# A change to a kernel

A Trainium2 kernel in raw Bass. Each change is traced through the code before it is run; then its result is given, and at the end why.

## The inputs

From the reference program:

~~~python
D_MODEL = 1024
BATCH = 1
SEQ = 256
DEPTH = 2
POOL_WINDOWS = (2, 4, 8, 16)
POOL_WIDTH = 512
POOL_GROUP = POOL_WIDTH // len(POOL_WINDOWS)
N_HEADS = 8
HEAD_DIM = 64
ATTN_WIDTH = N_HEADS * HEAD_DIM
MOBA_BLOCK = 256
MOBA_TOP_K = 3
Q_CHUNK = 64
ROPE_THETA = 10000.0
N_BRANCH = 2
IN_WIDTH = POOL_WIDTH + 3 * ATTN_WIDTH + N_BRANCH * D_MODEL
D_FF = 2816
EPS = 1e-6
NEG = -1e30
GRID_W = 64
NA_HEADS = 8
NA_HEAD_DIM = 64
NA_WIN_ROWS = 8
NA_WIN_COLS = 16
NA_W = NA_HEADS * NA_HEAD_DIM
RET_HEADS = 4
RET_QK_DIM = 128
RET_V_DIM = 256
RET_CHUNK = 128
RET_QK_W = RET_HEADS * RET_QK_DIM
RET_V_W = RET_HEADS * RET_V_DIM
ROPE_BASE = 10000.0
IN_SIZES = (NA_W, NA_W, NA_W, RET_QK_W, RET_QK_W, RET_V_W, RET_V_W, D_MODEL, D_MODEL)
IN_SPLITS = tuple(int(s) for s in np.cumsum(IN_SIZES)[:-1])
D_IN = int(sum(IN_SIZES))
CONV_W = 3
PLE_DIM = 256
LN_EPS = 1e-5
GN_EPS = 1e-6
DEEPNORM_ALPHA = (2.0 * DEPTH) ** 0.25
DEEPNORM_BETA = (8.0 * DEPTH) ** -0.25
def setup_inputs(seed=0):
    out = dict(first_inputs(seed))
    for name, value in second_inputs(seed + 1).items():
        if name != "x":
            out[name + "_2"] = value
    return out
def setup_inputs(seed=0):
    import zlib
    import numpy as np
    out = dict(_drawn_inputs(seed))
    spreads = {}
    factors = {'q_norm': 4.513,
     'k_norm': 4.336,
     'na_rpb_2': 59.161,
     'ret_decay_f_2': 24.512,
     'ret_decay_b_2': 24.624,
     'w_branch_a_2': 2.713,
     'conv_b_2': 8.0}
    for name, (base, spread) in spreads.items():
        noise = np.random.default_rng([zlib.crc32(name.encode()), seed]).standard_normal(out[name].shape)
        drawn = base * np.exp(spread * noise) if base else spread * noise
        out[name] = __import__('jax').numpy.asarray(drawn.astype(out[name].dtype))
    for name, factor in factors.items():
        out[name] = (out[name] * factor).astype(out[name].dtype)
    return out
~~~

## The kernel

This version passes the check below. Parts that the changes do not touch are left out, as marked.

~~~python
from contextlib import ExitStack
import numpy as np
import concourse.bass as bass
from concourse import mybir
F32 = mybir.dt.float32
F32R = mybir.dt.float32r
ACT = mybir.ActivationFunctionType
ALU = mybir.AluOpType
P = 128
T = 256
D = 1024
DT = D // P
TT = T // P
DEPTH = 2
# ... lines 15 to 17 left out
HALVES = HEADS // 2
WINDOWS = (2, 4, 8, 16)
POOL_EDGE = max(WINDOWS)
# ... lines 21 to 26 left out
ALPHA = (2.0 * DEPTH) ** 0.25
# ... lines 28 to 35 left out
MIX1 = 24
MIX2 = 42
# ... lines 38 to 44 stand in the diff
C_G1, C_B1, C_G2, C_B2, C_TAP, C_CONVB = 0, 8, 16, 24, 32, 32 + 3 * FT
C_LF = C_CONVB + FT
C_LB = C_LF + RET_HEADS
COLS2 = C_LB + RET_HEADS
K_IDENT, K_MEAN, K_HEAD = 0, P, 2 * P
# ... lines 50 to 57 left out
    def __init__(self, sem, hybrid, second=0, setup=0, between=0):
        self.sem = sem
        self.per = (hybrid, second)
        self.before = (setup, setup + DEPTH * hybrid + between)
class Place:
    def __init__(self, kind, layer):
        self.kind, self.layer = kind, layer
    def at(self, signal, n):
        return self.layer * signal.per[self.kind] + (signal.before[self.kind] + n)
# ... lines 67 to 69 left out
    for n, (kind, i) in enumerate((("A", 0), ("B", 0), ("A", 1), ("B", 1), ("D", 0))):
        step(kind, i, c0 + n, 0)
    with eng.Fori(0, PAIRS - 3) as turn:
        for n, (kind, lag) in enumerate((("A", 0), ("B", 0), ("D", 1))):
            step(kind, turn + (2 - lag), c0 + 5 + n, turn)
    for n, (kind, lag) in enumerate((("A", 0), ("B", 0), ("D", 1))):
        step(kind, PAIRS - 1 - lag, c0 + FFN_CHUNKS - 4 + n, 0)
    step("D", PAIRS - 1, c0 + FFN_CHUNKS - 1, 0)
def hybrid_and_neighbourhood_kernel(nc, xT, stream, cols1, cols2, pool_w, pT, rpb, consts, out):
    ctx = ExitStack()
    with ctx:
        def sb(name, shape, dt=F32):
            return ctx.enter_context(nc.sbuf_tensor(name, shape, dt))
        def sem(name):
            return ctx.enter_context(nc.semaphore(name))
        def signal(name, hybrid, second=0, setup=0, between=0):
            return Signal(sem(name), hybrid, second, setup, between)
# ... lines 87 to 90 left out
        in_parts = sb("in_parts", [P, 2, DT, T], F32R)
        in_hi, in_lo = in_parts[:, 0, :, :], in_parts[:, 1, :, :]
        att_hi = sb("att_hi", [P, HALVES, T], F32R)
        att_lo = sb("att_lo", [P, HALVES, T], F32R)
        br_parts = sb("br_parts", [P, 2, DT, T], F32R)
        br_hi, br_lo = br_parts[:, 0, :, :], br_parts[:, 1, :, :]
        hid_hi = sb("hid_hi", [P, 2, T], F32R)
        hid_lo = sb("hid_lo", [P, 2, T], F32R)
        ple_hi = sb("ple_hi", [P, 2, T], F32R)
        ple_lo = sb("ple_lo", [P, 2, T], F32R)
# ... lines 101 to 108 stand in the diff
        floor = sb("floor", [P, TT])
        k_floor = sb("k_floor", [P, TT])
        factor = sb("factor", [P, T])
        qk_var = sb("qk_var", [P, TT, 2 * HEADS])
        qk_rs = sb("qk_rs", [P, TT, 2 * HEADS])
        k_cols = sb("k_cols", [P, TT, 2 * P])
        stat = sb("stat", [P, 2, 8])
        group = sb("group", [P, 2, TT, 12])
        soft = sb("soft", [P, 2, TT, T])
        softT = sb("softT", [P, 2, TT, T])
# ... lines 119 to 125 left out
        area5 = sb("area5", [P, DT, T])
        work = area0
# ... lines 128 to 139 left out
        pool_both = area5[:, 0:4, :].rearrange("p a t -> p (a t)")
        pool_cur = area5[:, 4:6, :].rearrange("p a t -> p (a t)")
# ... lines 142 to 146 left out
        ple_out = area3
        ple_gate = area1
# ... lines 149 to 155 stand in the diff
        up_two = ctx.enter_context(nc.psum_tensor("up_two", [P, 2, 2, T], F32))
        banks += [gate_two[:, 0, :, :], gate_two[:, 1, :, :], up_two[:, 0, :, :], up_two[:, 1, :, :]]
# ... lines 158 to 169 left out
        mean_of = konst[:, K_MEAN:K_MEAN + P]
# ... lines 171 to 175 left out
        earlier = konst[:, K_DIST + TT * T:K_DIST + 2 * TT * T]
# ... lines 177 to 189 left out
        small_set = sem("small_set")
# ... lines 191 to 219 left out
        acc_done = signal("acc_done", 2 * (HALVES - 1), HALVES - 1)
# ... lines 221 to 246 left out
        merged_lo = signal("merged_lo", 4, 4)
# ... lines 248 to 277 left out
        ret_ready = signal("ret_ready", 0, RET_HEADS)
        ple_split_hi = signal("ple_split_hi", 0, 1)
# ... lines 280 to 290 stand in the diff
        ln_rstd = signal("ln_rstd", 0, 2)
        ln_scaled = signal("ln_scaled", 0, 2 * DT)
# ... lines 293 to 318 left out
        def _(pool):
            pool.memset(softT[:, 0, 0, :], 0.0).then_inc(warm_set, 1)
            pool.memset(eps6, EPS).then_inc(small_set, 1)
            pool.memset(eps5, LN_EPS).then_inc(small_set, 1)
            pool.memset(minus_half, -0.5).then_inc(small_set, 1)
# ... lines 324 to 329 stand in the diff
                                          if len(base.shape) > 2 else minus_half.broadcast_to([P, TT]), ALU.pow)
            def rest(out, whole, upper):
                return pool.tensor_tensor(out, whole, upper.bitcast(F32), ALU.subtract)
# ... lines 333 to 339 stand in the diff
                here = Place(0, layer)
                norm(here, 0)
# ... lines 342 to 351 left out
                for k in range(len(WINDOWS)):
# ... lines 353 to 356 left out
                    pool.tensor_tensor(sums[k % 2][:, k:4, back:T], src[:, k:4, back:T], src[:, k:4, 0:T - back],
                                       ALU.add).then_inc(pool_step.sem, 1)
# ... lines 359 to 361 left out
                for b in range(2):
                    first = sums[b][:, b:4:2, 0:POOL_EDGE]
                    pool.tensor_tensor(first, first, edge[:, b:4:2, :], ALU.mult).then_inc(pool_step.sem, 1)
                pool.wait_ge(pool_step.sem, here.at(pool_step, 10))
                for g in range(len(WINDOWS)):
                    pool.tensor_tensor(sums[g % 2][:, g, :], sums[g % 2][:, g, :],
                                       small[:, 3 + g:4 + g].broadcast_to([P, T]), ALU.mult).then_inc(pool_step.sem, 1)
# ... lines 369 to 373 left out
            def load_tables(l, n):
# ... lines 375 to 380 left out
                pool.tensor_tensor(rows, rows, masks, ALU.add).then_inc(bias_ready.sem, 1)
            pool.wait_ge(pool_y.sem, DEPTH)
            load_tables(0, 1)
            for layer in range(DEPTH):
# ... lines 385 to 388 left out
                for h in range(RET_HEADS):
                    pool.tensor_tensor(decays[:, h, :], later, cur[:, C_LF + h:C_LF + h + 1].broadcast_to([P, TT * T]),
                                       ALU.mult).then_inc(dist_step.sem, 1)
                    pool.tensor_tensor(backward[:, h, :], earlier, cur[:, C_LB + h:C_LB + h + 1].broadcast_to([P, TT * T]),
                                       ALU.mult).then_inc(dist_step.sem, 1)
# ... lines 394 to 408 left out
                rest(ple_lo[:, :, :], ple_in[:, :, :], ple_hi[:, :, :]).then_inc(ple_split.sem, 1)
# ... lines 410 to 416 left out
        def _(act):
# ... lines 418 to 420 left out
            def chunk_done(here, c, turn=0):
                act.wait_ge(w_used[c % SLOTS], here.uses(c, turn) + 1)
            def split_after(here, c, turn=0):
                split_hi(c % SLOTS, here.uses(c, turn) + 1)
# ... lines 425 to 484 left out
            def turn_halves(here, n, two):
# ... lines 486 to 488 left out
                for at in range(0, P, half):
                    other = at + half if at // half % 2 == 0 else at - half
                    act.dma_start(place[at:at + half], two[other:other + half]).then_inc(qk_turned[n % 2].sem, 16)
# ... lines 492 to 511 left out
            act.wait_ge(small_set, SMALL)
# ... lines 513 to 520 left out
            for layer in range(DEPTH):
# ... lines 522 to 527 left out
                for m in range(MIX1):
# ... lines 529 to 531 left out
                    if m < 4:
# ... lines 533 to 537 left out
                        act.activation(qk_sq[:, m % 2, :], flat(bank[:, :, :]), ACT.Square).then_inc(qk_sq_ready.sem, 1)
# ... lines 539 to 610 left out
            for layer in range(DEPTH):
# ... lines 612 to 617 left out
                def shifted_upper(n, col_b):
                    for k in range(DT):
                        act.wait_ge(ln_scaled.sem, here.at(ln_scaled, DT * n + k + 1))
                        act.activation(br_hi[:, k, :], work[:, k, :], ACT.Identity,
                                       bias=cur[:, col_b + k:col_b + k + 1]).then_inc(xs_hi.sem, 1)
                def shifted(n, col_b):
                    for k in range(DT):
# ... lines 625 to 637 stand in the diff
                        act.wait_ge(x_new.sem, here.at(x_new, 0))
                    bank = banks[4 + m % 2 if m < 38 else m - 34]
# ... lines 640 to 645 left out
                    elif m < 10:
                        two = ret_qk[:, 2 * (m - 6):2 * (m - 5), :]
                        act.activation(two, bank[:, :, :], ACT.Copy).then_inc(mix_evac.sem, 1)
# ... lines 649 to 682 left out
                    if 0 <= m - 18 < RET_HEADS:
                        h = m - 18
                        split_after(here, m)
# ... lines 686 to 688 left out
                    if m == 24:
                        act.wait_ge(ple_in_sem, (layer + 1) * 16)
                        act.activation(ple_hi[:, :, :], ple_in[:, :, :], ACT.Copy).then_inc(ple_split_hi.sem, 1)
                    if 28 <= m < 31:
                        split_after(here, m)
                        merged_upper(here, merged2, br_hi, m - 28)
# ... lines 695 to 703 stand in the diff
                            e = act.activation(ple_out[:, 2 * a:2 * a + 2, :], banks[4 + a][:, :, :], ACT.Copy)
                        e.then_inc(mix_evac.sem, 1)
                        variance(0)
                        shifted_upper(0, C_B1)
                    elif m == 37:
                        split_after(here, m)
# ... lines 710 to 712 left out
                        shifted(0, C_B1)
                    elif not 0 <= m - 18 < RET_HEADS:
                        split_after(here, m)
                def step(kind, i, c, turn):
# ... lines 717 to 719 left out
                    if kind == "A":
                        lower_half(up_gate, gate_two).then_inc(gate_part.sem, 1)
                        act.wait_ge(gate_sum.sem, here.at(gate_sum, i + 1))
                        for a in range(2):
                            mid = cur[:, bass.ds(i * 2 + (C_TAP + FT + a), 1)]
                            add = cur[:, bass.ds(i * 2 + (C_CONVB + a), 1)]
                            e = act.activation(glu_a[:, a, :], up_gate[:, a, :], ACT.Identity, bias=add, scale=mid)
                        e.then_inc(gate_act.sem, 1)
                    if kind == "B":
# ... lines 729 to 736 left out
                        for a in range(2):
                            mid = cur[:, bass.ds(i * 2 + (C_TAP + FT + FT // 2 + a), 1)]
                            add = cur[:, bass.ds(i * 2 + (C_CONVB + FT // 2 + a), 1)]
# ... lines 740 to 745 left out
                        if c == CHUNKS[1] - 3:
                            if layer < DEPTH - 1:
                                split_after(here, c, turn)
# ... lines 749 to 753 left out
                    elif c == CHUNKS[1] - 2:
                        if layer < DEPTH - 1:
                            chunk_done(here, c, turn)
                            split_after(here, c, turn)
# ... lines 758 to 764 stand in the diff
                shifted(1, C_B2)
        @block.vector
        def _(dve):
            def split_lo(s, uses):
                dve.wait_ge(hi_ready[s], uses + 1)
                dve.tensor_tensor(w_lo[:, s, :], raw[:, s, :], w_hi[:, s, :].bitcast(F32), ALU.subtract
                                  ).then_inc(lo_ready[s], 1)
            def chunk_done(here, c, turn=0):
                dve.wait_ge(w_used[c % SLOTS], here.uses(c, turn) + 1)
            def split_after(here, c, turn=0):
                split_lo(c % SLOTS, here.uses(c, turn) + 1)
# ... lines 776 to 783 left out
            def sum_squares(here, n):
                first = squares_of[n][:, 0:2, :]
                for j in range(1, HALVES):
# ... lines 787 to 789 left out
                    dve.tensor_tensor(first, first, squares_of[n][:, 2 * j:2 * j + 2, :], ALU.add).then_inc(sq_sum.sem, 1)
            def norm_factor(here, n):
                dve.wait_ge(rstd_ready.sem, here.at(rstd_ready, n + 1))
                dve.tensor_copy(factor[:, :], rstd_norms[n]).then_inc(factor_ready.sem, 1)
                dve.wait_ge(factor_ready.sem, here.at(factor_ready, n + 1))
            def merged_lower(here, j, merged, upper, lower):
                dve.wait_ge(merged_hi.sem, here.at(merged_hi, j + 1))
                rest(lower[:, 2 * j:2 * j + 2, :], merged[:, 2 * j:2 * j + 2, :], upper[:, 2 * j:2 * j + 2, :]
                     ).then_inc(merged_lo.sem, 1)
# ... lines 799 to 804 left out
            def ffn(here, c0, f, n_next, next_gains):
                final = c0 + FFN_CHUNKS - 1
                def scaled_gate(i):
                    dve.wait_ge(gate_sum.sem, here.at(gate_sum, i + (f * PAIRS + 1)))
                    dve.tensor_tensor(glu_a, glu_a, factors, ALU.mult).then_inc(gate_scaled.sem, 1)
                def scaled_up(i):
                    dve.wait_ge(up_sum.sem, here.at(up_sum, i + (f * PAIRS + 1)))
                    dve.tensor_tensor(glu_b, glu_b, factors, ALU.mult).then_inc(up_scaled.sem, 1)
                def product(i):
                    dve.wait_ge(up_scaled.sem, here.at(up_scaled, i + (f * PAIRS + 1)))
                    dve.wait_ge(gate_act.sem, here.at(gate_act, i + (f * PAIRS + 1)))
                    dve.tensor_tensor(hidden, glu_a, glu_b, ALU.mult).then_inc(prod_ready.sem, 1)
                def step(kind, i, c, turn):
# ... lines 818 to 846 left out
                    elif c == final:
                        for j in range(HALVES):
                            if j < HALVES - 1:
                                dve.wait_ge(acc_done.sem, here.at(acc_done, f * (HALVES - 1) + j + 1))
                            else:
                                chunk_done(here, c)
                            two = x[:, 2 * j:2 * j + 2, :]
                            dve.scalar_tensor_tensor(out=two, in0=banks[j][:, :, :], scalar=0.5, in1=two, op0=ALU.mult,
                                                     op1=ALU.add).then_inc(x_ready.sem, 1)
# ... lines 856 to 889 left out
            def turn_pairs(here, n, two, cos, sin):
# ... lines 891 to 893 left out
                dve.tensor_tensor(turned, turned, table(sin), ALU.mult).then_inc(qk_sin.sem, 1)
                dve.tensor_tensor(two, two, table(cos), ALU.mult).then_inc(qk_cos.sem, 1)
                dve.wait_ge(qk_sin.sem, here.at(qk_sin, n + 1))
                dve.wait_ge(qk_cos.sem, here.at(qk_cos, n + 1))
                dve.tensor_tensor(two, two, turned, ALU.add).then_inc(qk_ready.sem, 1)
# ... lines 899 to 912 left out
            for layer in range(DEPTH):
# ... lines 914 to 916 left out
                for m in range(MIX1):
# ... lines 918 to 926 left out
                    if 6 <= m < 16:
                        branch, j = (m - 8) // HALVES, (m - 8) % HALVES
                        out = u[:, 2 * (m - 6):2 * (m - 5), :] if m < 8 else gates1[branch][:, 2 * j:2 * j + 2, :]
                        dve.tensor_tensor(out, banks[4 + m % 2][:, :, :], factors, ALU.mult).then_inc(mix_scaled.sem, 1)
# ... lines 931 to 935 left out
                    if 3 <= m < 7:
                        p = m - 3
                        two = qk[:, 2 * p:2 * p + 2, :]
                        turn_pairs(here, p, two, K_COS1, K_SIN1)
                        if p >= 2:
                            dve.wait_ge(qk_ready.sem, here.at(qk_ready, p + 1))
                            dve.wait_ge(k_spread.sem, here.at(k_spread, p - 1))
                            dve.tensor_tensor(two, two, banks[p][:, :, :], ALU.mult).then_inc(k_normed.sem, 1)
# ... lines 944 to 980 left out
                    if m >= 20:
                        j = m - 20
                        two = x[:, 2 * j:2 * j + 2, :]
                        dve.tensor_tensor(two, two, banks[j][:, :, :], ALU.add).then_inc(x_ready.sem, 1)
# ... lines 985 to 996 left out
            dve.tensor_tensor(last[:, :, 0:RET_HEADS], steps[3][:, :, 0:RET_HEADS], steps[2][:, :, 0:RET_HEADS],
                              ALU.subtract).then_inc(decay_step, 1)
            dve.tensor_tensor(last[:, :, RET_HEADS:], steps[2][:, :, RET_HEADS:], steps[3][:, :, RET_HEADS:],
                              ALU.subtract).then_inc(decay_step, 1)
            dve.wait_ge(decay_step, 3)
            for layer in range(DEPTH):
# ... lines 1003 to 1020 stand in the diff
                        dve.scalar_tensor_tensor(out=br_lo[:, k, :], in0=work[:, k, :],
                                                 scalar=cur[:, col_b + k:col_b + k + 1],
                                                 in1=br_hi[:, k, :].bitcast(F32), op0=ALU.add, op1=ALU.subtract
# ... lines 1024 to 1029 stand in the diff
                        if lower and k >= 3:
                            shifted_lower(k - 3)
                    if lower:
                        for k in range(DT - 3, DT):
                            shifted_lower(k)
                for m in range(MIX2):
                    chunk_done(here, m)
# ... lines 1037 to 1054 left out
                    if 0 <= m - 18 < RET_HEADS:
# ... lines 1056 to 1058 left out
                        dve.tensor_tensor(gated, gated, banks[6][:, :, :], ALU.mult).then_inc(ret_y.sem, 1)
# ... lines 1060 to 1088 left out
                    if 28 <= m < 32:
# ... lines 1090 to 1093 left out
                        dve.tensor_tensor(part, part, banks[j % 2][:, :, :], ALU.mult).then_inc(branch_evac.sem, 1)
                        dve.wait_ge(branch_evac.sem, here.at(branch_evac, 3 + j))
                        dve.tensor_tensor(merged2[:, f:f + 2, :], merged2[:, f:f + 2, :], part, ALU.add
                                          ).then_inc(merged_ready.sem, 1)
                        if j >= 1:
# ... lines 1099 to 1110 stand in the diff
                        dve.wait_ge(mix_evac.sem, here.at(mix_evac, 29 + j))
                        dve.tensor_tensor(flat(two), flat(two), ple_gate[:, j % 2, :], ALU.mult).then_inc(ple_mul.sem, 1)
                        dve.wait_ge(ple_mul.sem, here.at(ple_mul, j + 1))
                        dve.scalar_tensor_tensor(out=x[:, 2 * j:2 * j + 2, :], in0=x[:, 2 * j:2 * j + 2, :], scalar=ALPHA,
                                                 in1=two, op0=ALU.mult, op1=ALU.add).then_inc(base_ready.sem, 1)
                    if m >= 8 and m % 2 == 0 and (m - 8) // 2 < HALVES:
                        attention_lower(here, (m - 8) // 2)
# ... lines 1118 to 1128 stand in the diff
                    for a in range(2):
                        w = cur[:, bass.ds(i * 2 + (first + a), 1)]
                        e = dve.scalar_tensor_tensor(out=out[:, a, 1:T], in0=bank[:, a, 0:T - 1], scalar=w,
                                                     in1=out[:, a, 1:T], op0=ALU.mult, op1=ALU.add)
                    e.then_inc(left.sem, 1)
                    dve.wait_ge(left.sem, here.at(left, n))
                    for a in range(2):
                        w = cur[:, bass.ds(i * 2 + (first + 2 * FT + a), 1)]
# ... lines 1137 to 1139 left out
                def step(kind, i, c, turn):
# ... lines 1141 to 1149 left out
                    if kind == "B":
# ... lines 1151 to 1163 left out
                        dve.tensor_tensor(hidden, glu_a, glu_b, ALU.mult).then_inc(prod_ready.sem, 1)
# ... lines 1165 to 1169 left out
                        hidden_lower(here, i + 1)
                    if c < CHUNKS[1] - 3 or c == CHUNKS[1] - 3 and layer < DEPTH - 1:
# ... lines 1172 to 1188 stand in the diff
                layer_norm(1, C_G2, C_B2, layer < DEPTH - 1)
        @block.tensor
        def _(pe):
            def take(here, c, turn=0):
                pe.wait_ge(lo_ready[c % SLOTS], here.uses(c, turn) + 1)
            def product(out, whi, wlo, xhi, xlo, start, stop):
                pe.matmul(out, whi, xlo, start=start, stop=False, skip_group_check=True)
                pe.matmul(out, wlo, xhi, start=False, stop=False, skip_group_check=True)
                return pe.matmul(out, whi, xhi, start=False, stop=stop, skip_group_check=True)
            def features(c, outs, hi, lo, tiles, k_first=None, fresh=True, stop=True, tile_done=None):
                s, width = c % SLOTS, len(outs) * P
                def one(f, k):
                    at = k * width + f * P
                    return product(outs[f], w_hi[:, s, at:at + P], w_lo[:, s, at:at + P], hi[:, k, :], lo[:, k, :],
                                   start=fresh and k == 0 and f % 2 == 0, stop=stop and k == tiles - 1)
                if k_first is not None:
                    for k in range(tiles):
                        k_first(k)
                        for f in range(len(outs)):
                            e = one(f, k)
                else:
                    for f in range(len(outs)):
                        for k in range(tiles):
                            e = one(f, k)
                        if tile_done and f < len(outs) - 1:
                            tile_done(f, e)
                return e.then_inc(w_used[s], 1)
            def halves(c, pair, parts, k_first=lambda k: None):
                s = c % SLOTS
                for k in range(DT):
                    k_first(k)
                    for f in range(2):
                        at = k * 2 * P + f * P
                        pe.matmul(pair[:, f, :, :], w_hi[:, s, at:at + P], parts[:, :, k, :], start=k == 0, stop=False,
                                  skip_group_check=True)
# ... lines 1224 to 1226 left out
            def two(bank):
# ... lines 1228 to 1237 left out
            def square_mean(here, n):
# ... lines 1239 to 1241 left out
                for a in range(TT):
                    for f in range(2):
                        e = pe.matmul(means[n][:, a:a + 1], squares_of[n][:, f, a * P:(a + 1) * P], mean_of[:, 0:1],
                                      start=f == 0, stop=f == 1, skip_group_check=True)
                e.then_inc(ss_ready.sem, 1)
            def spread(out, cols):
                for a in range(TT):
                    e = pe.matmul(out[:, a * P:(a + 1) * P], cols(a), ident, start=True, stop=True, skip_group_check=True)
# ... lines 1250 to 1264 stand in the diff
                        take(here, c, turn)
                    if kind == "D":
# ... lines 1267 to 1269 left out
                        else:
                            features(c, acc, hid_hi, hid_lo, 2, fresh=c == c0 + 4, stop=False)
# ... lines 1272 to 1303 left out
            def weigh_values(here, j, keys):
# ... lines 1305 to 1308 left out
                for k in range(TT):
                    n = P * sum(k * P < keys[a] for a in range(TT))
                    for half in range(2):
                        rows = slice(HEAD_DIM * half, HEAD_DIM * (half + 1))
                        h = 2 * j + half
                        e = pe.matmul(banks[7][rows, j % 2, T - n:T], v_tok[:, k, h * HEAD_DIM:(h + 1) * HEAD_DIM],
                                      flat(softT[:, half, :, :])[:, at:at + n], start=k == 0, stop=k == TT - 1,
                                      skip_group_check=True)
# ... lines 1317 to 1322 left out
            for layer in range(DEPTH):
# ... lines 1324 to 1328 left out
                def norm_start(n, c0):
# ... lines 1330 to 1340 left out
                    def start(c):
                        k_first = unscaled(n) if c == c0 else spread_at if c == c0 + 2 else None
                        if layer == 0 and n == 0 and c < 2:
                            k_first = first_pieces(c)
# ... lines 1345 to 1358 left out
                for m in range(MIX1):
# ... lines 1360 to 1377 left out
                    elif 16 <= m < 20:
                        at = (0, 2, 4, 2)[m - 16]
                        outs = two(banks[at]) + two(banks[at + 1])
                        hi, lo = (in_hi, in_lo) if m < 18 else (att_hi, att_lo)
                        features(c, outs, hi, lo, HALVES, tile_done=second_half if m == 19 else None)
                    elif m == 20:
                        features(c, two(banks[m - 20]), in_hi, in_lo, DT, k_first=lambda k: pe.wait_ge(
                            merged_lo.sem, here.at(merged_lo, k // 2 + 1)))
# ... lines 1386 to 1406 left out
                    if m == 10:
                        pe.wait_ge(pool_d.sem, here.at(pool_d, 4))
                        pe.wait_ge(pool_w_ready.sem, here.at(pool_w_ready, 1))
                        for g in range(4):
                            e = pe.matmul(banks[g // 2][:, g % 2, :], pool_cur[:, g * P:(g + 1) * P], sums[g % 2][:, g, :],
                                          start=True, stop=True, skip_group_check=True)
# ... lines 1413 to 1418 left out
                        pe.wait_ge(k_normed.sem, here.at(k_normed, 2))
                        scores(here, (m - 7) // 2, CAUSAL_KEYS)
# ... lines 1421 to 1440 stand in the diff
                    spread_factor(rstd_ln).then_inc(ln_rstd.sem, 1)
                def settled(n):
# ... lines 1443 to 1447 left out
                for m in range(MIX2):
# ... lines 1449 to 1468 left out
                    if m == 0:
                        features(m, two(bank), br_hi, br_lo, DT, k_first=settled(-1))
                    elif m in (4, 5) or 10 <= m < 14:
                        tokens(m, bank, br_hi, br_lo)
                    elif m in (22, 23):
# ... lines 1474 to 1476 left out
                        features(m, two(banks[at]) + two(banks[at + 1]), att_hi, att_lo, HALVES)
                    elif 28 <= m < 32:
# ... lines 1479 to 1492 stand in the diff
                    elif m == 38:
                        features(m, two(bank), br_hi, br_lo, DT, k_first=settled(0))
                    else:
                        features(m, two(bank), br_hi, br_lo, DT)
# ... lines 1497 to 1512 left out
                    if 0 <= m - 16 < RET_HEADS:
# ... lines 1514 to 1517 left out
                        for a in range(TT):
                            for k in range(TT):
                                e = pe.matmul(banks[h % 2][:, a, :], softT[:, h % 2, k, a * P:(a + 1) * P],
                                              ret_v[:, k, h * RET_V:(h + 1) * RET_V], start=k == 0, stop=k == TT - 1,
                                              skip_group_check=True)
# ... lines 1523 to 1532 left out
                def up_start(c):
                    if c < MIX2 + 2:
                        pe.wait_ge(mix_evac.sem, here.at(mix_evac, 30 if c == MIX2 else 32))
# ... lines 1536 to 1542 stand in the diff
def _constants():
    f32 = np.float32
# ... lines 1545 to 1582 left out
        at = i * T + (D_FF if kind == "B" else 0)
# ... lines 1584 to 1588 left out
def _columns(w, n, first=0):
# ... lines 1590 to 1654 left out
~~~

## The check

Each version is built for the chip and then run in the instruction-level simulator with its race detector on. The run must end, and the outputs must be finite and agree with the reference within bounds. A version can fail by a data race, a semaphore race, a deadlock, NaN or inf, wrong values, a read of memory that it has not written, or a refusal by the build. The simulator fills memory that was never written with NaN and refuses most reads of bytes that still belong to an earlier tile.

## Change 1, to the kernel above

~~~diff
--- before.py
+++ after.py
@@ -38,7 +38,7 @@
 CHUNKS = (2 * FFN_CHUNKS + MIX1, MIX2 + FFN_CHUNKS)
 USES = tuple(c // SLOTS for c in CHUNKS)
 STREAM = DEPTH * sum(CHUNKS)
-SMALL = 4 + len(WINDOWS)
+SMALL = 5 + len(WINDOWS)
 C_FFN1, C_MIX, C_FFN2, C_GATE, C_SCALE, C_Q, C_K = 0, 8, 16, 24, 40, 44, 45
 COLS1 = 46
 FT = 2 * D_FF // P
@@ -101,8 +101,9 @@
         konst = sb("konst", [P, CONSTS])
         col1 = sb("col1", [P, DEPTH + 1, COLS1])
         col2 = sb("col2", [P, DEPTH, COLS2])
-        small = sb("small", [P, 8])
+        small = sb("small", [P, 9])
         eps6, eps5, minus_half, floor0 = small[:, 0:1], small[:, 1:2], small[:, 2:3], small[:, 7:8]
+        minus_part = small[:, 8:9]
         decay = sb("decay", [P, 4, DEPTH * 2 * RET_HEADS])
         ms = sb("ms", [P, TT])
         rs = sb("rs", [P, TT])
@@ -149,7 +150,8 @@
         up_other = area1[:, 0, :].rearrange("p (a t) -> p a t", a=2)
         turned_places = ((softT[:, 0, :, :], softT[:, 1, :, :]), (ret_turn, ret_turn2[:, :, :]))
         backward = area3[:, :, :].rearrange("p (h m) t -> p h (m t)", h=RET_HEADS)
-        z_pairs = area5[:, 0:2, :]
+        c_sums = area5[:, 0:2, :]
+        offset_sq = factor
         decays = area5[:, :, :].rearrange("p (h m) t -> p h (m t)", h=RET_HEADS)
         banks = [ctx.enter_context(nc.psum_tensor(f"bank{b}", [P, 2, T], F32)) for b in range(4)]
         gate_two = ctx.enter_context(nc.psum_tensor("gate_two", [P, 2, 2, T], F32))
@@ -280,11 +282,19 @@
         ple_split = signal("ple_split", 0, 1)
         ple_mul = signal("ple_mul", 0, 4)
         base_ready = signal("base_ready", 0, 4)
-        z_ready = signal("z_ready", 0, 2 * HALVES)
-        z_sum = signal("z_sum", 0, 4)
-        mu_ready = signal("mu_ready", 0, 2)
+        first_done = signal("first_done", 0, 1)
+        z_ready = signal("z_ready", 0, 4)
+        shift_ready = signal("shift_ready", 0, 2)
+        x_shifted = signal("x_shifted", 0, 2 * (HALVES - 1))
         c_ready = signal("c_ready", 0, 2 * HALVES)
         c_sq = signal("c_sq", 0, 2 * HALVES)
+        c_sum1 = signal("c_sum1", 0, 2)
+        c_sum2 = signal("c_sum2", 0, 2)
+        csq_sum1 = signal("csq_sum1", 0, 2)
+        csq_sum2 = signal("csq_sum2", 0, 4)
+        offset_ready = signal("offset_ready", 0, 2)
+        offset_squared = signal("offset_squared", 0, 2)
+        centred = signal("centred", 0, 2 * HALVES)
         var_ready = signal("var_ready", 0, 2)
         ln_var = signal("ln_var", 0, 2)
         ln_rs = signal("ln_rs", 0, 2)
@@ -324,6 +334,7 @@
             for g, w in enumerate(WINDOWS):
                 pool.memset(small[:, 3 + g:4 + g], 1.0 / w).then_inc(small_set, 1)
             pool.memset(floor0, HEAD_DIM * EPS * EPS).then_inc(small_set, 1)
+            pool.memset(minus_part, -1.0 / P).then_inc(small_set, 1)
             pool.wait_ge(small_set, SMALL)
             def power(out, base):
                 return pool.tensor_tensor(out, base, minus_half.unsqueeze(1).broadcast_to([P, *base.shape[1:]])
@@ -333,7 +344,13 @@
             def norm(here, n):
                 pool.wait_ge(ms_ready.sem, here.at(ms_ready, n + 1))
                 power(rs[:, :], ms[:, :]).then_inc(rs_ready.sem, 1)
+            def first_sums(here, n):
+                pool.wait_ge(c_ready.sem, here.at(c_ready, HALVES * n + 2))
+                pool.tensor_tensor(c_sums, x[:, 0:2, :], x[:, 2:4, :], ALU.add).then_inc(c_sum1.sem, 1)
+                pool.wait_ge(c_sq.sem, here.at(c_sq, HALVES * n + 2))
+                pool.tensor_tensor(work[:, 0:2, :], work[:, 0:2, :], work[:, 2:4, :], ALU.add).then_inc(csq_sum1.sem, 1)
             def layer_norm(here, n):
+                first_sums(here, n)
                 pool.wait_ge(ln_var.sem, here.at(ln_var, n + 1))
                 power(rs[:, :], ms[:, :]).then_inc(ln_rs.sem, 1)
             for layer in range(DEPTH):
@@ -625,13 +642,16 @@
                         act.wait_ge(ln_scaled.sem, here.at(ln_scaled, DT * n + k + 1))
                         act.activation(x[:, k, :], work[:, k, :], ACT.Identity, bias=cur[:, col_b + k:col_b + k + 1]
                                        ).then_inc(x_new.sem, 1)
-                def centred_squares(n):
+                def shifted_squares(n, pairs):
                     if n == 1:
                         act.wait_ge(x_new.sem, here.at(x_new, DT))
-                    for j in range(HALVES):
+                    for j in pairs:
                         act.wait_ge(c_ready.sem, here.at(c_ready, HALVES * n + j + 1))
                         act.activation(work[:, 2 * j:2 * j + 2, :], x[:, 2 * j:2 * j + 2, :], ACT.Square
                                        ).then_inc(c_sq.sem, 1)
+                def offset_square(n):
+                    act.wait_ge(offset_ready.sem, here.at(offset_ready, n + 1))
+                    act.activation(offset_sq[:, :], banks[6][:, 1, :], ACT.Square).then_inc(offset_squared.sem, 1)
                 for m in range(MIX2):
                     chunk_done(here, m)
                     if m == 0 and layer:
@@ -695,9 +715,16 @@
                     elif m == 31:
                         merged_upper(here, merged2, br_hi, m - 28)
                         split_after(here, m)
-                    elif m == 35:
+                    elif m == 33:
                         split_after(here, m)
-                        centred_squares(0)
+                        shifted_squares(0, (0, 1))
+                    elif m in (34, 35):
+                        if m == 34:
+                            split_after(here, m)
+                        shifted_squares(0, (m - 32,))
+                        if m == 35:
+                            split_after(here, m)
+                            offset_square(0)
                     elif m == 36:
                         split_after(here, m)
                         for a in range(2):
@@ -758,7 +785,8 @@
                     elif not final:
                         split_after(here, c, turn)
                 ffn_walk(act, MIX2, step)
-                centred_squares(1)
+                shifted_squares(1, range(HALVES))
+                offset_square(1)
                 variance(1)
                 if layer < DEPTH - 1:
                     shifted_upper(1, C_B2)
@@ -1003,18 +1031,48 @@
                 here = Place(1, layer)
                 cur = col2[:, layer, :]
                 split_lo(2, here.uses(2))
-                def centred(n):
-                    dve.wait_ge(mu_ready.sem, here.at(mu_ready, n + 1))
-                    mu = banks[6][:, 0:1, :].broadcast_to([P, 2, T])
+                away = banks[6][:, 0:1, :].broadcast_to([P, 2, T])
+                def first_tile(n, k):
+                    if n == 0:
+                        e = dve.scalar_tensor_tensor(out=x[:, k, :], in0=x[:, k, :], scalar=ALPHA, in1=banks[0][:, k, :],
+                                                     op0=ALU.mult, op1=ALU.add)
+                    else:
+                        e = dve.tensor_tensor(x[:, k, :], x[:, k, :], banks[0][:, k, :], ALU.add)
+                    e.then_inc(z_ready.sem, 1)
+                def first_shifted(n):
+                    dve.wait_ge(shift_ready.sem, here.at(shift_ready, n + 1))
+                    dve.wait_ge(z_ready.sem, here.at(z_ready, 2 * n + 2))
+                    dve.tensor_tensor(x[:, 0:2, :], x[:, 0:2, :], away, ALU.add).then_inc(c_ready.sem, 1)
+                def input_shifted(n, j):
+                    two = x[:, 2 * j:2 * j + 2, :]
+                    if n == 0:
+                        e = dve.scalar_tensor_tensor(out=two, in0=two, scalar=ALPHA, in1=away, op0=ALU.mult, op1=ALU.add)
+                    else:
+                        e = dve.tensor_tensor(two, two, away, ALU.add)
+                    e.then_inc(x_shifted.sem, 1)
+                def pair_shifted(n, j):
+                    two = x[:, 2 * j:2 * j + 2, :]
+                    dve.wait_ge(x_shifted.sem, here.at(x_shifted, (HALVES - 1) * n + j))
+                    dve.tensor_tensor(two, two, banks[j][:, :, :], ALU.add).then_inc(c_ready.sem, 1)
+                def shifted_sum(n):
+                    dve.wait_ge(c_sum1.sem, here.at(c_sum1, n + 1))
+                    dve.wait_ge(c_ready.sem, here.at(c_ready, HALVES * n + 3))
+                    dve.tensor_tensor(c_sums, c_sums, x[:, 4:6, :], ALU.add).then_inc(c_sum2.sem, 1)
+                def square_sums(n):
+                    first = work[:, 0:2, :]
+                    for j in (2, 3):
+                        if j == 2:
+                            dve.wait_ge(csq_sum1.sem, here.at(csq_sum1, n + 1))
+                        else:
+                            dve.wait_ge(csq_sum2.sem, here.at(csq_sum2, 2 * n + 1))
+                        dve.wait_ge(c_sq.sem, here.at(c_sq, HALVES * n + j + 1))
+                        dve.tensor_tensor(first, first, work[:, 2 * j:2 * j + 2, :], ALU.add).then_inc(csq_sum2.sem, 1)
+                def centre(n):
+                    offset = banks[6][:, 1:2, :].broadcast_to([P, 2, T])
+                    dve.wait_ge(offset_squared.sem, here.at(offset_squared, n + 1))
                     for j in range(HALVES):
                         two = x[:, 2 * j:2 * j + 2, :]
-                        dve.tensor_tensor(two, two, mu, ALU.subtract).then_inc(c_ready.sem, 1)
-                def pair_sum(n, j):
-                    dve.wait_ge(z_ready.sem, here.at(z_ready, HALVES * n + j + 1))
-                    if j == 2:
-                        dve.wait_ge(z_sum.sem, here.at(z_sum, 2 * n + 1))
-                    dve.tensor_tensor(z_pairs, x[:, 0:2, :] if j == 1 else z_pairs, x[:, 2 * j:2 * j + 2, :], ALU.add
-                                      ).then_inc(z_sum.sem, 1)
+                        dve.tensor_tensor(two, two, offset, ALU.subtract).then_inc(centred.sem, 1)
                 def layer_norm(n, col, col_b, lower=True):
                     def shifted_lower(k):
                         dve.wait_ge(xs_hi.sem, here.at(xs_hi, DT * n + k + 1))
@@ -1024,6 +1082,8 @@
                                                  ).then_inc(xs_ready.sem, 1)
                     dve.wait_ge(ln_rstd.sem, here.at(ln_rstd, n + 1))
                     for k in range(DT):
+                        if k % 2 == 0:
+                            dve.wait_ge(centred.sem, here.at(centred, HALVES * n + k // 2 + 1))
                         dve.scalar_tensor_tensor(out=work[:, k, :], in0=x[:, k, :], scalar=cur[:, col + k:col + k + 1],
                                                  in1=rstd_ln, op0=ALU.mult, op1=ALU.mult
                                                  ).then_inc(ln_scaled.sem, 1)
@@ -1099,12 +1159,20 @@
                             merged_lower(here, j - 1, merged2, br_hi, br_lo)
                         if j == HALVES - 1:
                             merged_lower(here, j, merged2, br_hi, br_lo)
-                    if 32 <= m < 36:
-                        two = x[:, 2 * (m - 32):2 * (m - 31), :]
-                        dve.scalar_tensor_tensor(out=two, in0=two, scalar=ALPHA, in1=banks[m - 32][:, :, :], op0=ALU.mult,
-                                                 op1=ALU.add).then_inc(z_ready.sem, 1)
-                        if m in (33, 34):
-                            pair_sum(0, m - 32)
+                    if m == 32:
+                        for k in range(2):
+                            first_tile(0, k)
+                    elif m == 33:
+                        first_shifted(0)
+                        for j in range(1, HALVES):
+                            input_shifted(0, j)
+                        pair_shifted(0, 1)
+                    elif m == 34:
+                        pair_shifted(0, 2)
+                        shifted_sum(0)
+                    elif m == 35:
+                        pair_shifted(0, 3)
+                        square_sums(0)
                     if m >= 38:
                         j = m - 38
                         two = ple_out[:, 2 * j:2 * j + 2, :]
@@ -1118,11 +1186,11 @@
                     if 0 <= m - 5 < HEADS:
                         softmax_weights(here, m - 5, ALL_KEYS)
                     if m == 35:
-                        centred(0)
+                        centre(0)
                         split_after(here, m)
                     elif m == 36:
+                        layer_norm(0, C_G1, C_B1)
                         split_after(here, m)
-                        layer_norm(0, C_G1, C_B1)
                     elif not 0 <= m - 16 < RET_HEADS:
                         split_after(here, m)
                 def taps(out, bank, i, first, left, done, n):
@@ -1172,17 +1240,25 @@
                         split_after(here, c, turn)
                     elif final:
                         dve.wait_ge(base_ready.sem, here.at(base_ready, 4))
-                        for j in range(HALVES):
-                            if j < HALVES - 1:
-                                dve.wait_ge(acc_done.sem, here.at(acc_done, j + 1))
-                            else:
-                                chunk_done(here, c)
-                            two = x[:, 2 * j:2 * j + 2, :]
-                            dve.tensor_tensor(two, two, banks[j][:, :, :], ALU.add).then_inc(z_ready.sem, 1)
-                            if j in (1, 2):
-                                pair_sum(1, j)
+                        dve.wait_ge(first_done.sem, here.at(first_done, 1))
+                        first_tile(1, 0)
+                        dve.wait_ge(shift_ready.sem, here.at(shift_ready, 2))
+                        input_shifted(1, 1)
+                        input_shifted(1, 2)
+                        dve.wait_ge(acc_done.sem, here.at(acc_done, 1))
+                        first_tile(1, 1)
+                        first_shifted(1)
+                        dve.wait_ge(acc_done.sem, here.at(acc_done, 2))
+                        pair_shifted(1, 1)
+                        input_shifted(1, 3)
+                        dve.wait_ge(acc_done.sem, here.at(acc_done, 3))
+                        pair_shifted(1, 2)
+                        shifted_sum(1)
+                        chunk_done(here, c)
+                        pair_shifted(1, 3)
+                        square_sums(1)
                 ffn_walk(dve, MIX2, step)
-                centred(1)
+                centre(1)
                 if layer < DEPTH - 1:
                     chunk_done(here, CHUNKS[1] - 2)
                     split_after(here, CHUNKS[1] - 2)
@@ -1250,15 +1326,24 @@
                 return e
             def spread_factor(out):
                 return spread(out, lambda a: rs[:, a:a + 1].broadcast_to([P, P]))
+            def shift(here, n):
+                pe.wait_ge(z_ready.sem, here.at(z_ready, 2 * n + 1))
+                pe.matmul(banks[6][:, 0, :], minus_part.broadcast_to([P, P]), x[:, 0, :], start=True, stop=True
+                          ).then_inc(shift_ready.sem, 1)
             def ffn_final(here, c, f):
                 s = c % SLOTS
-                for t in range(DT):
+                for t in range(DT) if here.kind == 0 else (0, 2, 1, 3, 4, 5, 6, 7):
                     for k in range(2):
                         at = k * D + t * P
                         e = product(acc[t], w_hi[:, s, at:at + P], w_lo[:, s, at:at + P], att_hi[:, k, :],
                                     att_lo[:, k, :], start=False, stop=k == 1)
                     if t % 2:
                         e.then_inc(acc_done.sem if t < DT - 1 else w_used[s], 1)
+                    if here.kind == 1:
+                        if t == 0:
+                            e.then_inc(first_done.sem, 1)
+                        elif t == 2:
+                            shift(here, 1)
             def ffn(here, c0, f, start, parts):
                 def step(kind, i, c, turn):
                     if not (here.kind == 0 and here.layer == 0 and f == 0 and c in (0, 1)):
@@ -1421,20 +1506,26 @@
                 ffn(here, FFN_CHUNKS + MIX1, 1, norm_start(2, FFN_CHUNKS + MIX1), br_parts)
             for layer in range(DEPTH):
                 here = Place(1, layer)
-                def mean(n):
-                    pe.wait_ge(z_sum.sem, here.at(z_sum, 2 * n + 2))
+                def offset(n):
+                    pe.wait_ge(c_sum2.sem, here.at(c_sum2, n + 1))
                     for f in range(2):
-                        pe.matmul(banks[6][:, 0, :], mean_of, z_pairs[:, f, :], start=f == 0, stop=False)
-                    pe.wait_ge(z_ready.sem, here.at(z_ready, HALVES * (n + 1)))
-                    for f in (DT - 2, DT - 1):
-                        e = pe.matmul(banks[6][:, 0, :], mean_of, x[:, f, :], start=False, stop=f == DT - 1)
-                    e.then_inc(mu_ready.sem, 1)
+                        pe.matmul(banks[6][:, 1, :], mean_of, c_sums[:, f, :], start=f == 0, stop=False,
+                                  skip_group_check=True)
+                    pe.wait_ge(c_ready.sem, here.at(c_ready, HALVES * (n + 1)))
+                    for f in range(2):
+                        e = pe.matmul(banks[6][:, 1, :], mean_of, x[:, DT - 2 + f, :], start=False, stop=f == 1,
+                                      skip_group_check=True)
+                    e.then_inc(offset_ready.sem, 1)
                 def variance(n):
-                    for f in range(DT):
-                        pe.wait_ge(c_sq.sem, here.at(c_sq, HALVES * n + f // 2 + 1))
+                    pe.wait_ge(csq_sum2.sem, here.at(csq_sum2, 2 * n + 2))
+                    for f in range(2):
                         for a in range(TT):
-                            e = pe.matmul(banks[7][:, 0, a:a + 1], work[:, f, a * P:(a + 1) * P], mean_of[:, 0:1],
-                                          start=f == 0 and a == 0, stop=f == DT - 1, skip_group_check=True)
+                            pe.matmul(banks[7][:, 0, a:a + 1], work[:, f, a * P:(a + 1) * P], mean_of[:, 0:1],
+                                      start=f == 0 and a == 0, stop=False, skip_group_check=True)
+                    pe.wait_ge(offset_squared.sem, here.at(offset_squared, n + 1))
+                    for a in range(TT):
+                        e = pe.matmul(banks[7][:, 0, a:a + 1], offset_sq[:, a * P:(a + 1) * P], minus_part,
+                                      start=False, stop=True, skip_group_check=True)
                     e.then_inc(var_ready.sem, 1)
                 def ln_factor(n):
                     pe.wait_ge(ln_rs.sem, here.at(ln_rs, n + 1))
@@ -1479,14 +1570,13 @@
                         features(m, two(banks[m % 2]), in_hi, in_lo, DT)
                     elif 32 <= m < 36:
                         features(m, two(banks[m - 32]), br_hi, br_lo, DT, k_first=None if m > 32 else lambda k: pe.wait_ge(
-                            merged_lo.sem, here.at(merged_lo, k // 2 + 1)))
-                        if m == 35:
-                            mean(0)
+                            merged_lo.sem, here.at(merged_lo, k // 2 + 1)),
+                                 tile_done=(lambda f, e: shift(here, 0)) if m == 33 else None)
                     elif m in (36, 37):
                         at = 4 if m == 36 else 2
                         outs = two(banks[at]) + two(banks[at + 1])
                         if m == 36:
-                            features(m, outs, ple_hi, ple_lo, 2)
+                            features(m, outs, ple_hi, ple_lo, 2, k_first=lambda k: offset(0) if k == 1 else None)
                             variance(0)
                         else:
                             features(m, outs, ple_hi, ple_lo, 2, k_first=lambda k: ln_factor(0) if k == 1 else None)
@@ -1536,7 +1626,7 @@
                         halves(c, gate_two if c == MIX2 else up_two, br_parts)
                     return c < MIX2 + 2
                 ffn(here, MIX2, 0, up_start, br_parts)
-                mean(1)
+                offset(1)
                 variance(1)
                 ln_factor(1)
     return nc
~~~

### Trace

1. The diff, hunk by hunk.
- `SMALL` becomes 5 + 4 = 9.
- `small` grows to `[P, 9]`; `minus_part` is column 8.
- `z_pairs` becomes `c_sums` (`area5[:, 0:2, :]`); `offset_sq` aliases `factor`.
- `z_sum` and `mu_ready` go; `z_ready` drops to 4 per layer; ten signals are added.
- Pool: memset of `minus_part`; `first_sums` writes `c_sums` and `work[:, 0:2]`.
- ACT: `shifted_squares` at m = 33, 34, 35 and after the walk; `offset_square` reads `banks[6][:, 1, :]`.
- DVE: new helpers, a `centred` wait in `layer_norm`, new code at m = 32 to 36 and in the final chunk.
- PE: `shift` writes `banks[6][:, 0, :]`; `ffn_final` runs tiles 0, 2, 1, 3...; `offset` writes `banks[6][:, 1, :]`; `variance` gains two matmuls on `offset_sq`, and its loop over `f` shrinks from `DT` to 2.

2. `small_set`. The memsets are eps6, eps5, minus_half, four windows, floor0 and minus_part: 9, equal to `SMALL`. PE reads `minus_part` in `shift` behind `z_ready`, far downstream of `act.wait_ge(small_set, SMALL)`.

3. Counts per layer. `z_ready`: 2 + 2 = 4. `x_shifted`: 3 + 3 = 6 = `2 * (HALVES - 1)` with HALVES = 4. `c_ready`: (1 + 3) twice = 8. `c_sq`: 2 + 1 + 1 + 4 = 8. `csq_sum2`: 4. `centred`: 8. `first_done`: 1. The rest: 2 each. All match the declarations. The order for n = 1 is `input_shifted` 1, 2, 3, giving values 4, 5, 6; `pair_shifted(1, j)` waits for 3 + j. These agree.

4. Arithmetic. Shift s = −mean of tile 0 over the partitions; c = z + s. For pairs 1 to 3 at n = 0, c = ALPHA·x + s + bank. Offset = mean of c through `mean_of`. Variance = mean(c²) − offset², because `offset_sq` is equal on all 128 partitions and is weighted by −1/128. Then c − offset = z − mean. The algebra holds, and s keeps the cancellation small.

5. Written-bits. `shift` starts bank 6 and writes half 0. `offset` at f = 0 has `start=True`, which clears bits and leaves data, then accumulates in half 1. In bank 7 the first matmul clears, column 1 overwrites on a clear bit, and the later ones add. No other start on these banks lies between.

6. Is the PE read of `x[:, 0, :]` ordered? `shift` waits `z_ready` ≥ 2n + 1, which is `first_tile(n, 0)`. The overwrite in `first_shifted` waits `shift_ready` ≥ n + 1 and `z_ready` ≥ 2n + 2. Both directions close.

7. Bank 6, the PE write of `offset` against DVE reads of `away`. The Trainium skill (PSUM — Partial Sum Buffer) states that two engines on one bank and quadrant collide even on disjoint columns. For n = 0 the reads are `first_shifted` and three `input_shifted`. `offset` waits `c_sum2` ≥ 1. `shifted_sum` waited for `c_ready` ≥ 3, and `pair_shifted(0, 2)` waited for `x_shifted` ≥ 2. `input_shifted(0, 3)` is issued earlier on the DVE FIFO than `shifted_sum`, but no wait names `x_shifted` ≥ 3 before the first two `offset` matmuls. The same holds for n = 1 with `input_shifted(1, 3)`. The cover is the completion of a later DVE instruction, `shifted_sum`, on a queue that the same page calls strict FIFO, with four or fewer instructions between. The earlier access is a read, of other bytes. This is a weak link, not a shown fault.

8. Bank 6, ACT against DVE. `offset_square` waits `offset_ready`; `centre` waits `offset_squared` ≥ n + 1, so its reads follow the ACT read. That wait also orders the overwrite of x: ACT's squares of x precede `offset_square`, `square_sums` waited for `c_sq` up to 4n + 4 and `csq_sum1`, PE's reads of `x[:, 6:8]` finish before `offset_ready`, and Pool's read finishes before `c_sum1`, awaited in `shifted_sum`.

9. Bank 6, the earlier shift. `shift(0)` now runs at m = 33 instead of `mean(0)` at 35. The printed earlier reader is the DVE product at m = 18 to 21; `z_ready` comes much later on DVE. `shift(1)` now runs inside `ffn_final`, and banks[6] is `up_two[:, 0]`, which holds the last B chunk. The hidden values of the last pair derive from it, and the final D chunk consumes them (`att_hi`, `att_lo`) before `shift`. ACT and DVE readers of `up_two` feed `prod_ready`; the waits of PE there are left out.

10. Final chunk, banks 0 and 1. PE order: t = 0 (bank 0 half 0), `first_done`, t = 2 (bank 1), `shift`, t = 1 (bank 0 half 1). DVE `first_tile(1, 0)` reads bank 0 after `first_done`. PE writes t = 1 only after `shift` waited `z_ready` ≥ 3, the completion of that read. `acc_done` values: t = 1 gives 1, t = 3 gives 2, t = 5 gives 3, t = 7 gives `w_used`. Bank 1 is complete at t = 3, and `pair_shifted(1, 1)` waits for 2. At t = 0 only one increment is attached, since `t % 2` is 0. This closes.

11. Deadlock, n = 0. At DVE m = 32 the two `first_tile` wait for `w_used` of chunk 32 only. PE at m = 33, after f = 0, waits `z_ready` ≥ 1: met. `take(34)` needs the split after the earlier use of that slot. ACT splits at m = 33 and 34 before it waits on `c_ready`; DVE at m = 33 waits `shift_ready`, already given. At m = 35 ACT runs `shifted_squares(0, (3,))`, which needs `pair_shifted(0, 3)` behind chunk 35, then `split_after`, then `offset_square`. This needs `offset(0)`, which lies inside chunk 36 after `take(36)`. `lo_ready` for chunk 36 comes from `split_after(36 − SLOTS)`. `SLOTS` is left out, but `split_lo(2, ...)` shows at least 3 slots, so that split is at m ≤ 33. DVE `centre(0)` then waits on `offset_squared`, with `c_sum2` and `c_ready` ≥ 4 already issued. DVE's split of m = 35 follows `centre`, and feeds chunk 38 or later. At m = 36 `layer_norm` needs `ln_factor(0)` in chunk 37, fed by the split at m ≤ 34. The delayed split of m = 36 feeds chunk 39 or later, which `layer_norm` does not need. No cycle.

12. `work` (area0). ACT now writes pairs 0 and 1 at m = 33, two chunks earlier. The other aliases of area0 are left out. `gates2` is last read by the add into `merged2` at m = 31, before `c_ready`. For n = 1 the wait on `x_new` stays. In `layer_norm` the DVE write of `work` follows `ln_rstd`, downstream of `variance`.

13. Pool's `first_sums` stands at the head of `layer_norm`; its call sites are left out. It waits `c_ready` ≥ 4n + 2 and `c_sq` ≥ 4n + 2, neither printed as depending on later Pool work. Both SBUF inputs start at partition 0, and Pool touches no PSUM. `c_sums` of n = 1 is written after PE's n = 0 reads, through the norm chain.

14. `offset_sq` on `factor`: the printed users are in the first kernel part. ACT's write for n = 1 follows `variance(0)` through `var_ready`. Operands: each DVE instruction has one PSUM input; the broadcast stationary operand has a free step of 0 with dim 0 intact, fp32 like `x`.

15. Weighing. No printed line gives a certain fault. The riskiest new access is the `offset` write into bank 6, closed by `pe.wait_ge(c_sum2.sem, here.at(c_sum2, n + 1))` on an instruction issued after all reads of `away`. Next comes the earlier write of `work`. The forecast is a pass, with a data race as the likeliest alternative.

Verdict before the run: it passes the check (chance of passing: 66 in 100).

### Result

The version passed the check. It also gave the right result on a Trainium2 chip.

## Why change 1 passed

A near version failed with a data race:

~~~text
PsumBankConflict: PSUM bank conflict (core 0): Activation READ(up_two) and the earlier DVE READ(up_two) both use PSUM bank 6, partitions 0-31, and nothing orders them: the earlier instruction is DVE instruction #995 and engine Activation is only synchronized with DVE instructions through #989.
Prior Instruction I-3744 : DVE TensorTensor out=[dt.float32@x_set+1536:[[2048, 128], [1, 512]]] in=[dt.float32@x_set+1536:[[2048, 128], [1, 512]], dt.float32@up_two_set+256:[[1024, 128], [0, 2], [1, 256]]] op=AluOpType.subtract  update:S[centred]++1
[cut]
~~~

From that version to this one:

~~~diff
--- before.py
+++ after.py
@@ -1070,5 +1070,5 @@
                 def centre(n):
                     offset = banks[6][:, 1:2, :].broadcast_to([P, 2, T])
-                    dve.wait_ge(offset_ready.sem, here.at(offset_ready, n + 1))
+                    dve.wait_ge(offset_squared.sem, here.at(offset_squared, n + 1))
                     for j in range(HALVES):
                         two = x[:, 2 * j:2 * j + 2, :]
@@ -1243,9 +1243,10 @@
                         dve.wait_ge(first_done.sem, here.at(first_done, 1))
                         first_tile(1, 0)
+                        dve.wait_ge(shift_ready.sem, here.at(shift_ready, 2))
+                        input_shifted(1, 1)
+                        input_shifted(1, 2)
                         dve.wait_ge(acc_done.sem, here.at(acc_done, 1))
                         first_tile(1, 1)
                         first_shifted(1)
-                        input_shifted(1, 1)
-                        input_shifted(1, 2)
                         dve.wait_ge(acc_done.sem, here.at(acc_done, 2))
                         pair_shifted(1, 1)
@@ -1332,5 +1333,5 @@
             def ffn_final(here, c, f):
                 s = c % SLOTS
-                for t in range(DT):
+                for t in range(DT) if here.kind == 0 else (0, 2, 1, 3, 4, 5, 6, 7):
                     for k in range(2):
                         at = k * D + t * P
@@ -1342,5 +1343,5 @@
                         if t == 0:
                             e.then_inc(first_done.sem, 1)
-                        elif t == 1:
+                        elif t == 2:
                             shift(here, 1)
             def ffn(here, c0, f, start, parts):
~~~

The most fragile place is PSUM bank 6, which is `up_two[:, 0, :, :]`. The change gives its second half two readers on two engines: `offset_square` on ACT and the four subtractions of `centre` on DVE. The Trainium skill (PSUM — Partial Sum Buffer) gives the rule: two engines may not be on one bank and quadrant at once, even when both only read. The message applies the same rule.

The line that keeps it right is `dve.wait_ge(offset_squared.sem, here.at(offset_squared, n + 1))`. ACT increments `offset_squared` on the read itself, so `centre` starts after that read ends.

The near version waited on `offset_ready` there, the signal that also releases ACT, so neither read was ordered against the other. The prior instruction is a subtract that updates `centred`, writes `x_set+1536` (6 × 256, pair j = 3) and reads `up_two_set+256` with step 0 and count 2, the `offset` broadcast. The ACT instruction is cut from the message; it is likely `offset_square`. The numbers fit: 995 − 989 = 6, the two additions of `square_sums` and the four subtractions, so #989 is likely `pair_shifted(n, 3)`, whose `c_ready` ACT awaits in `shifted_squares`.

Before the change `centred` read `mu` from this bank, and no printed ACT read shared that window.

The trace in hindsight. Step 8 decided it: it named the `offset_squared` wait that the near version lacked. Step 15 ranked the `offset` write as riskier than this pair.

Step 14 is false in "each DVE instruction has one PSUM input": `shifted_sum` and `square_sums` have none.

The doubt of step 7 is settled for the check: it accepted the `c_sum2` wait, and the message counts order by DVE instruction number. The earlier write of `work` in step 12 also raised no race.

Steps 5, 9, 10, 11, 12 and 13 rested partly on left-out lines: other starts on the banks, PE waits, the mapping of `acc`, `SLOTS`, the aliases of `area0` and Pool's call sites.

To carry over. When a change gives a PSUM result a second reader on another engine, check that one reader waits for the other's completion; both waiting on the producer's signal leaves two reads of one bank unordered.
